# A change to a kernel

A Trainium2 kernel in raw Bass. Each change is traced through the code before it is run; then its result is given, and at the end why.

## The inputs

From the reference program:

~~~python
D_MODEL = 1024
BATCH = 1
SEQ = 512
DEPTH = 2
DEC_BATCH = 8
DEC_SEQ = 8
PAST_LEN = 1024
PAGE_SIZE = 128
N_A_LAYERS = DEPTH // 2
N_B_LAYERS = DEPTH - N_A_LAYERS
D_FF = 2816
CONV_WIDTH = 31
CONV_INNER = D_MODEL
GROUPS = ((128, 1), (512, 4), (2048, 16))
N_GROUPS = 3
HEADS_PER_GROUP = 8
HEAD_DIM = 64
ATTN_WIDTH = HEADS_PER_GROUP * HEAD_DIM
Q_WIDTH = N_GROUPS * ATTN_WIDTH
KV_WIDTH = N_GROUPS * 2 * ATTN_WIDTH
N_BUCKETS = 32
MAX_DISTANCE = 2048
QBLOCK = 128
EPS = 1e-6
NEG_INF = -1e30
kernel_name = "yoco_conformer_dilated_attn_step"
_drawn_inputs = setup_inputs
def setup_inputs(seed: int = 0) -> dict:
    key = jax.random.key(seed)
    ks = jax.random.split(key, 24)
    def nrm(k, shape, scale):
        return jax.random.normal(k, shape, jnp.float32) * scale
    def buf(w):
        return min(w, PAST_LEN)
    kvshape = (2, HEADS_PER_GROUP, HEAD_DIM)
    return {
        "x_prompt": nrm(ks[0], (BATCH, SEQ, D_MODEL), 1.0),
        "x_sample": nrm(ks[1], (DEC_BATCH, DEC_SEQ, D_MODEL), 1.0),
        "state_conv": nrm(ks[2], (N_A_LAYERS, DEC_BATCH, CONV_WIDTH - 1, CONV_INNER), 0.5),
        "cache_kv_w128": nrm(ks[3], (DEC_BATCH, buf(GROUPS[0][0])) + kvshape, 1.0),
        "cache_kv_w512": nrm(ks[4], (DEC_BATCH, buf(GROUPS[1][0])) + kvshape, 1.0),
        "cache_kv_w2048": nrm(ks[5], (DEC_BATCH, buf(GROUPS[2][0])) + kvshape, 1.0),
        "norms": 1.0 + nrm(ks[6], (DEPTH, 3, D_MODEL), 0.02),
        "ffn_w_in": nrm(ks[7], (DEPTH, 2, D_MODEL, 2 * D_FF), D_MODEL ** -0.5),
        "ffn_w_out": nrm(ks[8], (DEPTH, 2, D_FF, D_MODEL), D_FF ** -0.5),
        "conv_w_pw1": nrm(ks[9], (N_A_LAYERS, D_MODEL, 2 * CONV_INNER), D_MODEL ** -0.5),
        "conv_b_pw1": nrm(ks[10], (N_A_LAYERS, 2 * CONV_INNER), 0.02),
        "conv_w_dw": nrm(ks[11], (N_A_LAYERS, CONV_WIDTH, CONV_INNER), CONV_WIDTH ** -0.5),
        "conv_b_dw": nrm(ks[12], (N_A_LAYERS, CONV_INNER), 0.02),
        "conv_ln_g": 1.0 + nrm(ks[13], (N_A_LAYERS, CONV_INNER), 0.02),
        "conv_ln_b": nrm(ks[14], (N_A_LAYERS, CONV_INNER), 0.02),
        "conv_w_pw2": nrm(ks[15], (N_A_LAYERS, CONV_INNER, D_MODEL), CONV_INNER ** -0.5),
        "conv_b_pw2": nrm(ks[16], (N_A_LAYERS, D_MODEL), 0.02),
        "norm_kv": 1.0 + nrm(ks[17], (D_MODEL,), 0.02),
        "w_kv": nrm(ks[18], (D_MODEL, KV_WIDTH), D_MODEL ** -0.5),
        "attn_w_q": nrm(ks[19], (N_B_LAYERS, D_MODEL, Q_WIDTH), D_MODEL ** -0.5),
        "attn_w_o": nrm(ks[20], (N_B_LAYERS, ATTN_WIDTH, D_MODEL), ATTN_WIDTH ** -0.5),
        "rel_bias": nrm(ks[21], (N_BUCKETS, N_GROUPS * HEADS_PER_GROUP), 0.5),
        "norm_final": 1.0 + nrm(ks[22], (D_MODEL,), 0.02),
    }
def setup_inputs(seed=0):
    import zlib
    import numpy as np
    out = dict(_drawn_inputs(seed))
    spreads = {}
    factors = {'conv_ln_g': 4.029,
     'conv_ln_b': 4.637,
     'conv_b_pw2': 2.859,
     'norm_kv': 8.162,
     'norm_final': 8.045}
    for name, (base, spread) in spreads.items():
        noise = np.random.default_rng([zlib.crc32(name.encode()), seed]).standard_normal(out[name].shape)
        drawn = base * np.exp(spread * noise) if base else spread * noise
        out[name] = __import__('jax').numpy.asarray(drawn.astype(out[name].dtype))
    for name, factor in factors.items():
        out[name] = (out[name] * factor).astype(out[name].dtype)
    return out
~~~

## The kernel

This version passes the check below. Parts that the changes do not touch are left out, as marked.

~~~python
import concourse.bass as bass
from concourse import mybir
import numpy as np
f32, f32r = mybir.dt.float32, mybir.dt.float32r
ALU, ACT, AX = mybir.AluOpType, mybir.ActivationFunctionType, mybir.AxisListType
P = 128
D, FF, SEQ, NB, NT = 1024, 2816, 512, 8, 8
SMP = NB * NT
TOK = SEQ + SMP
HALF = TOK // 2
KD, KF = D // P, FF // P
CW = 31
CD = 5
CP = KD - CD
HEADS, HD, AW = 8, 64, 512
PAIRS = HEADS * HD // P
# ... lines 17 to 28 left out
C1, C2, C0, CN = 0, 512, 1024, 1152
SC = CN + 3 * NT
# ... lines 31 to 46 left out
def bias_onehots():
# ... lines 48 to 74 left out
    rows = np.zeros((NT, P), np.float32)
# ... lines 76 to 80 left out
class Steps:
    def __init__(self, engine, sem):
        self.engine, self.sem, self.n, self.i, self.per = engine, sem, 0, None, 0
    def mark(self, instruction):
        instruction.then_inc(self.sem, 1)
        self.n += 1
    def wait(self, back=0):
        at = self.n - back
        self.engine.wait_ge(self.sem, at if self.i is None else self.i * self.per + at)
    def loop(self, i, per):
        self.i, self.per, self.start = i, per, self.n
    def end(self, times):
        assert self.n - self.start == self.per, (self.n - self.start, self.per)
        self.n, self.i = self.start + self.per * times, None
def trunk_program(nc, I, O):
    sb0 = (nc.sbuf_usable_end - nc.sbuf_bytes_remaining + 63) // 64 * 64
    at = [sb0]
    def place(name, shape, dt=f32):
        t = nc.alloc_sbuf_tensor_at(name, shape, dt, offset=at[0])
        at[0] += (int(np.prod(shape[1:])) * 4 + 31) // 32 * 32
        return t
    xT = place("xT", [P, KD, 2, HALF])
    hH = place("hH", [P, KD, 2, HALF], f32r)
    hL = place("hL", [P, KD, 2, HALF], f32r)
    wst = place("wst", [P, 4, SLOT])
    wH = place("wH", [P, 2, SLOT], f32r)
    wL = place("wL", [P, 2, SLOT], f32r)
    rstd = place("rstd", [P, 2, HALF])
    par = place("par", [P, KD, NPAR])
    ident = place("ident", [P, P])
    ones = place("ones", [P, P])
    ta = place("ta", [P, 2, HALF])
    tb = place("tb", [P, 2, HALF])
    eps = place("eps", [P, 1])
    rstdT = place("rstdT", [P, 8])
    void = place("void", [P, 1])
    A0 = at[0]
    def region(*what):
        at[0] = A0
        got = [place(*w) for w in what]
        assert at[0] <= A_END, (what, at[0] - A0)
        return got
    A_END = nc.sbuf_usable_end
    actH, actL = region(("actH", [P, KF, 2, HALF], f32r), ("actL", [P, KF, 2, HALF], f32r))
    xr, parR, relE, relq, E1, E2, Ebad, sel, selm, Rsb, sbias0 = region(
        ("xr", [P, TT, D]), ("parR", [NPAR, D]), ("relE", [33, 24]), ("relq", [P, 24]), ("E1", [33, R_LEN]),
        ("E2", [P, 2, SC]), ("Ebad", [NT, SC]), ("sel", [P, 2, 3, P]), ("selm", [NT, P]), ("Rsb", [24, R_LEN]),
        ("sbias0", [P, SC]))
    UW = 30 + SEQ + NB * (30 + NT)
# ... lines 130 to 133 left out
    c_end = at[0]
    at[0] = A0 + 2 * 384
    tS = place("tS", [P, 2, 4 * SMP])
    diagH, diagL, uH, uL = [], [], [], []
    for slot, base in enumerate((c_end - 2 * KD * TOK * 4, sb0 + KD * TOK * 4)):
        at[0] = base
        diagH.append(place(f"diagH{slot}", [P, CW, P], f32r))
        diagL.append(place(f"diagL{slot}", [P, CW, P], f32r))
        uH.append(place(f"uH{slot}", [P, 30 + SEQ], f32r))
        uL.append(place(f"uL{slot}", [P, 30 + SEQ], f32r))
    kvst, = region(("kvst", [P, 2, TT, AW]))
    qT, oT, kin, vin, bT, qc, kT, sP, pT, oS, stat = region(
# ... lines 146 to 154 stand in the diff
    at[0] = H0
    kTs, sS, ptS, sbias = (place("kTs", [P, PAIRS, SC]), place("sS", [P, SC]), place("ptS", [P, 10, P]),
                           place("sbias", [P, SC]))
    assert at[0] <= H0 + 2 * KD * TOK * 4
    at[0] = H0
    yg, yst = place("yg", [P, KD, 2, HALF]), place("yst", [P, 2, D])
    assert at[0] <= H0 + 2 * KD * TOK * 4
    ps = nc.alloc_psum_tensor("ps", [P, 8, 512], f32)
    def pair(p):
        return ps[:, 2 * p:2 * p + 2, 0:HALF]
    def tile(t, k):
        return t[:, k] if isinstance(k, int) else t[:, bass.ds(k, 1)].rearrange("p o a b -> p (o a) b")
    def tokens(t, k=None):
        return (t[:] if k is None else tile(t, k)).rearrange("p a b -> p (a b)")
    def column(k, row):
        return par[:, k:k + 1, row] if isinstance(k, int) else par[:, bass.ds(k, 1), row]
    rvec = nc.dram_tensor("rvec", (24, R_LEN), f32, kind="Internal").ap()
    sbd = nc.dram_tensor("sbd", (P, SC), f32, kind="Internal").ap()
    kvs = nc.dram_tensor("kvs", (TOK, 6 * AW), f32, kind="Internal").ap()
    kvs3 = kvs.rearrange("t (g x) -> (t g) x", g=3)
    names = """par_in x_in bias_in st_in rvec_out sbd_out sbias_in kv_out0 kv_out1 kv_copy cache_copy state_copy
        conv_out y_out w_h w_ready pe_chunk wo_even evac x_ready h_h h_ready sq_ready ss_done std_ready ssT_done
# ... lines 177 to 183 stand in the diff
    FB = {f"ffn{n}_in": KF * n for n in range(4)}
    HB, hn = {}, 0
    for name, k in (("ffn0_in", 8), ("pw1", 8), ("pw2", 8), ("ffn1_in", 8), ("kv", 8), ("ffn2_in", 8), ("q", 8),
                    ("wo", 4), ("ffn3_in", 8)):
        HB[name] = hn
        hn += k
    XV = dict(ffn0_in=0, pw1=1, ffn1_in=2, kv=3, ffn2_in=3, q=4, ffn3_in=5, final=6)
    GAIN = dict(ffn0_in=NORM, pw1=NORM + 1, ffn1_in=NORM + 2, kv=NORM_KV, ffn2_in=NORM + 3, q=NORM + 4,
                ffn3_in=NORM + 5, final=NORM_F)
    AFTER = dict(ffn0_out="pw1", pw2="ffn1_in", ffn1_out="kv", ffn2_out="q", wo="ffn3_in", ffn3_out="final")
    ROUND = dict(ffn0_in=1, pw1=2, ffn1_in=3, ffn2_in=4, q=5, ffn3_in=6)
    ROUNDT = dict(kv=1, final=2)
# ... lines 196 to 198 left out
    for n in range(4):
        w_view[f"ffn{n}_in"] = I["ffn_w_in"][n // 2, n % 2].rearrange("(k p) n -> p k n", p=P)
        w_view[f"ffn{n}_out"] = I["ffn_w_out"][n // 2, n % 2].rearrange("(k p) n -> p k n", p=P)
    w_view["pw1"] = I["conv_w_pw1"][0].rearrange("(k p) n -> p k n", p=P)
    w_view["pw2"] = I["conv_w_pw2"][0].rearrange("(k p) n -> p k n", p=P)
    w_view["kv"] = I["w_kv"].rearrange("(k p) n -> p k n", p=P)
    w_view["q"] = I["attn_w_q"][0].rearrange("(k p) n -> p k n", p=P)
    w_view["wo"] = I["attn_w_o"][0].rearrange("(k p) n -> p k n", p=P)
    def chunk_source(sp, ph, i, s):
        w = w_view[ph]
        def at_col(x):
            return x if isinstance(x, int) else sp.snap(x)
        if ph.endswith("_in") or ph == "pw1":
            half = FF if ph != "pw1" else D
            return w[:, :, bass.ds(at_col(i * 2 * P + s // 2 * P + s % 2 * half), P)]
        if ph.endswith("_out"):
            return w[:, s % 2 * (KF // 2):(s % 2 + 1) * (KF // 2), bass.ds(at_col(i * 2 * P + s // 2 * P), P)]
        if ph in ("pw2", "q"):
            return w[:, :, bass.ds(at_col(i * 4 * P + s * P), P)]
        if ph == "kv":
            return w[:, 2 * s:2 * s + 2, bass.ds(at_col(i * AW), AW)]
        return w[:, :, bass.ds(at_col(i * 8 * P + s * 2 * P), 2 * P)]
    @block.sync
    def _(sp):
        sp.dma_start(parR[NORM:NORM + 6, :], I["norms"].rearrange("a b n -> (a b) n")).then_inc(S["par_in"], 16)
        sp.dma_start(parR[NORM_KV:NORM_KV + 1, :], I["norm_kv"][None, :]).then_inc(S["par_in"], 16)
        sp.dma_start(parR[NORM_F:NORM_F + 1, :], I["norm_final"][None, :]).then_inc(S["par_in"], 16)
        sp.dma_start(parR[B_PW1:B_PW1 + 2, :], I["conv_b_pw1"].rearrange("a (b n) -> (a b) n", b=2)
                     ).then_inc(S["par_in"], 16)
        for row, name in ((B_DW, "conv_b_dw"), (LN_G, "conv_ln_g"), (LN_B, "conv_ln_b"), (B_PW2, "conv_b_pw2")):
            sp.dma_start(parR[row:row + 1, :], I[name]).then_inc(S["par_in"], 16)
        sp.dma_start(parR[W_DW:NPAR, :], I["conv_w_dw"][0]).then_inc(S["par_in"], 16)
        sp.dma_start(xr[:, 0:4, :], I["x_prompt"][0].rearrange("(k p) n -> p k n", p=P)).then_inc(S["x_in"], 16)
        sp.dma_start(xr[0:SMP, 4, :], I["x_sample"].rearrange("b t n -> (b t) n")).then_inc(S["x_in"], 16)
# ... lines 233 to 240 left out
        sp.dma_start(relE[0:32, :], I["rel_bias"]).then_inc(S["bias_in"], 16)
        for q in range(4):
            sp.dma_start(relq[32 * q:32 * q + 32, :], I["rel_bias"]).then_inc(S["bias_in"], 16)
        sp.dma_start(E1[:], I["onehot"]).then_inc(S["bias_in"], 16)
        sp.dma_start(E2[:], I["onehot_sample"].rearrange("h p c -> p h c")).then_inc(S["bias_in"], 16)
        sp.dma_start(Ebad[:], I["unseen_sample"]).then_inc(S["bias_in"], 16)
        sp.dma_start(selm[:], I["unseen_rows"]).then_inc(S["bias_in"], 16)
# ... lines 248 to 250 left out
        def stream(ph, start=0):
# ... lines 252 to 255 left out
            else:
                with sp.Fori(start, n) as i:
# ... lines 258 to 262 left out
            chunk("pw1", 0, s)
        sp.wait_ge(S["pe_chunk"], CB["pw1"])
        sp.dma_start(stR[:], I["state_conv"][0].rearrange("(h b) t n -> (b t) h n", h=2)).then_inc(S["st_in"], 16)
        stream("pw1", 1)
        for ph in ("pw2", "ffn1_in", "ffn1_out", "kv", "ffn2_in", "ffn2_out", "q", "wo"):
            stream(ph)
        sp.wait_ge(S["rvec_out"], 16)
        sp.wait_ge(S["sbd_out"], 16)
        sp.wait_ge(S["kv_out0"], 16 * 6)
# ... lines 272 to 278 stand in the diff
                for kv, dst, sem in ((0, kin, "k_in"), (1, vin, "v_in")):
                    if kv and j and not g:
                        sp.wait_ge(S["pv_done"], 8 * j)
                    src = kvs[0:SEQ, (2 * g + kv) * AW + j * P:(2 * g + kv) * AW + (j + 1) * P]
                    src = src.rearrange("(k p) n -> p k n", p=P) if g == 0 else src.rearrange("(a r) n -> a r n", r=4)
                    sp.dma_start(dst[:, 4 * g:4 * g + 4, :], src).then_inc(S[sem], 16)
            if j:
                sp.wait_ge(S["s_evac"], 1 + 8 * j)
            for h2 in range(2):
                h = 2 * j + h2
                for g, (off, step, col, n) in enumerate(((0, 4, 0, T0W), (R0_LEN, 1, T0W, P),
                                                         (R0_LEN + R1_LEN, 1, T0W + P, P))):
                    src = bass.AP(rt, (8 * g + h) * R_LEN + off, [[step, P], [1, n]])
                    sp.dma_start(bT[:, h2, col:col + n], src).then_inc(S["b_in"], 16)
# ... lines 293 to 314 stand in the diff
        sp.wait_ge(S["cache_copy"], 16 * 24)
        sp.wait_ge(S["state_copy"], 16)
        sp.wait_ge(S["conv_out"], 16 * 9)
        for t in range(TT):
            sp.wait_ge(S["y_ready"], t + 1)
            if t < 4:
                sp.dma_start(O["y_prompt"][0, t * P:(t + 1) * P, :], yst[:, t % 2, :]).then_inc(S["y_out"], 16)
            else:
                sp.dma_start(O["y_sample"].rearrange("b t n -> (b t) n"), yst[0:SMP, t % 2, :]
# ... lines 324 to 326 left out
    def _(pool):
        me = Steps(pool, S["pool_self"])
        me.mark(nc.gpsimd.memset(ident[:], 0.0))
        me.wait()
        nc.gpsimd.affine_select(out=ident[:], in_=ident[:], compare_op=ALU.not_equal, fill=1.0, base=0,
                                pattern=[[-1, P]], channel_multiplier=1).then_inc(S["ident_ready"], 1)
        def squares(version):
            for k in range(KD):
                pool.wait_ge(S["x_ready"], KD * version + k + 1)
                if k == 0:
                    me.mark(nc.gpsimd.tensor_tensor(tokens(tb), tokens(xT, k), tokens(xT, k), ALU.mult))
                    continue
                me.mark(nc.gpsimd.tensor_tensor(tokens(ta), tokens(xT, k), tokens(xT, k), ALU.mult))
                me.wait()
                add = nc.gpsimd.tensor_tensor(tokens(tb), tokens(tb), tokens(ta), ALU.add)
                if k < KD - 1:
                    me.mark(add)
                    me.wait()
                else:
                    add.then_inc(S["sq_ready"], 1)
        def shift_cache(g, entries=range(NB), ph=None, start=0, every=0):
            for at_, b in enumerate(entries):
                if ph:
                    pool.wait_ge(S["pe_chunk"], CB[ph] + start + at_ * every)
                n = CACHE[g] - NT
                src = I[f"cache_kv_w{WIN[g]}"][b, NT:CACHE[g]].rearrange("t v h d -> t (v h d)")
                dst = O[f"kv{g}_sample"][b, 0:n].rearrange("t v h d -> t (v h d)")
                pool.dma_start(dst, src).then_inc(S["cache_copy"], 16)
# ... lines 355 to 359 left out
        pool.dma_start(O["conv_sample"][0, :, 0:CW - 1 - NT], I["state_conv"][0, :, NT:]).then_inc(S["state_copy"], 16)
        def diag_low(n):
            nc.gpsimd.tensor_tensor(diagL[n % 2][:], ident[:].rearrange("p (o c) -> p o c", o=1).broadcast_to([P, CW, P]),
                                    wdL[:, n, :].rearrange("p (k o) -> p k o", o=1).broadcast_to([P, CW, P]),
                                    ALU.mult).then_inc(S["diag_l"], 1)
# ... lines 365 to 368 left out
        def sample_taps(q):
# ... lines 370 to 383 left out
            for k in range(CW):
                if k < CW - 1:
                    if k:
                        me.wait()
                    product(k + 1)
                if k == 0:
                    me.wait(1)
                    nx = nc.gpsimd.tensor_tensor(
                        c, term(0), par[:, tiles, B_DW:B_DW + 1].broadcast_to([P, 4, SMP]), ALU.add)
                else:
                    me.wait(1 if k < CW - 1 else 0)
# ... lines 395 to 418 left out
        for n in range(6):
            pool.wait_ge(S["kv_evac"], 5 * n + 10)
            cols = slice(n * AW, (n + 1) * AW)
            out = S[f"kv_out{n % 2}"]
            pool.dma_start(kvs[0:SEQ, cols].rearrange("(k p) n -> p k n", p=P), kvst[:, n % 2, 0:4, :]).then_inc(out, 16)
            pool.dma_start(kvs[SEQ:TOK, cols], kvst[0:SMP, n % 2, 4, :]).then_inc(out, 16)
        pool.wait_ge(S["kv_out0"], 16 * 6)
        pool.wait_ge(S["kv_out1"], 16 * 6)
        for g in range(3):
            keep = min(WIN[g], SEQ)
            cols = slice(2 * g * AW, 2 * (g + 1) * AW)
            pool.dma_start(O[f"kv{g}_prompt"][0].rearrange("t v h d -> t (v h d)"), kvs[SEQ - keep:SEQ, cols]
                           ).then_inc(S["kv_copy"], 16)
            pool.dma_start(O[f"kv{g}_sample"][:, CACHE[g] - NT:].rearrange("b t v h d -> b t (v h d)"),
                           kvs[SEQ:TOK, cols].rearrange("(b t) n -> b t n", t=NT)).then_inc(S["kv_copy"], 16)
# ... lines 434 to 438 left out
    def _(act):
        me = Steps(act, S["act_self"])
        def split_high(c, s, size):
# ... lines 442 to 448 left out
            nc.scalar.copy(wH[:, s % 2, 0:size], wst[:, s, 0:size]).then_inc(S["w_h"], 1)
# ... lines 450 to 460 left out
        def std_tokens(ph):
            act.wait_ge(S["ssT_done"], ROUNDT[ph])
            nc.scalar.activation(rstdT[:, 0:4], ps[:, 6, 0:4], ACT.Sqrt, scale=1.0 / D, bias=eps[:, 0:1])
            nc.scalar.activation(rstdT[0:SMP, 4:5], ps[0:SMP, 6, 4:5], ACT.Sqrt, scale=1.0 / D,
                                 bias=eps[0:SMP, 0:1]).then_inc(S["stdT_ready"], 1)
        def ffn_in(ph):
            std(ph)
            n = CHUNKS[ph] // 4
            def body(i, last):
                for u in range(2):
# ... lines 471 to 474 left out
                    nc.scalar.activation(ta[:], ta[:], ACT.Silu).then_inc(S["silu_done"], 1)
                    split_high(i * 4 + (CB[ph] + 2 * u + 3), (2 * u + 3) % 4, size)
                    act.wait_ge(S["act_in"], f + (FB[ph] + 1))
                    nc.scalar.copy(tile(actH, f), tb[:]).then_inc(S["act_h"], 1)
# ... lines 479 to 499 left out
        for n, (a, b) in enumerate(((C1, C2), (C2, C0), (C0, SC))):
            nc.scalar.copy(sbias0[:, a:b], ps[:, 5 + n, 0:b - a]).then_inc(S["b_ev"], 1)
# ... lines 502 to 506 left out
        nc.scalar.copy(wdH[:], par[:, CD:KD, W_DW:NPAR]).then_inc(S["wd_h"], 1)
# ... lines 508 to 511 left out
        def u_high(n):
            act.wait_ge(S["u_ready"], CD + n + 1)
            nc.scalar.copy(uH[n % 2][:], ucat[:, CD + n, 0:30 + SEQ]).then_inc(S["uh_ready"], 1)
        def conv_out(n):
            act.wait_ge(S["conv_mm"], n + 1)
            nc.scalar.activation(tokens(cT, CD + n)[:, 0:SEQ], ps[:, 2 + n, :], ACT.Identity,
                                 bias=par[:, CD + n:CD + n + 1, B_DW]).then_inc(S["cp_ready"], 1)
        high = wdH[:].bitcast(f32)
        for ct in range(KD):
# ... lines 521 to 529 left out
            nc.scalar.activation(tb[:], tb[:], ACT.Sigmoid, bias=column(ct, B_PW1 + 1)).then_inc(S["glu_done"], 1)
# ... lines 531 to 542 left out
        for n in range(4):
            rows = 30 if n < 2 else SMP
# ... lines 545 to 547 left out
        for k in range(KD):
# ... lines 549 to 551 left out
            nc.scalar.activation((ta, tb)[k % 2][:], cT[:, k], ACT.Square).then_inc(S["csq_ready"], 1)
# ... lines 553 to 555 left out
        for k in range(KD):
            act.wait_ge(S["ln_in"], k + 1)
            me.mark(nc.scalar.activation(cT[:, k], cT[:, k], ACT.Silu, scale=par[:, k:k + 1, LN_G],
                                         bias=par[:, k:k + 1, LN_B]))
            me.wait()
            nc.scalar.copy(cH[:, k], cT[:, k]).then_inc(S["h_h"], 1)
# ... lines 562 to 568 left out
        std_tokens("kv")
        with act.Fori(0, 5) as i:
            for s in range(4):
                split_high(i * 4 + (CB["kv"] + 2 + s), (s + 2) % 4, SIZE["kv"])
        for s in range(4):
            split_high(CB["kv"] + 20 + 2 + s, (s + 2) % 4, SIZE["kv"] if s < 2 else NEXT_SIZE["kv"])
# ... lines 575 to 584 left out
        with act.Fori(0, PAIRS) as j:
            act.wait_ge(S["kt_tr"], j + 1)
            nc.scalar.copy(kT[:, 2, :], ps[:, 2, :]).then_inc(S["kt_a"], 1)
            def exp(u):
                act.wait_ge(S["sm_ready"], j * 8 + (u + 1))
                o = u % 2
                nc.scalar.activation(sP[:, o, :], sP[:, o, :], ACT.Exp, bias=stat[:, u:u + 1],
                                     accum_out=stat[:, 8 + u:9 + u]).then_inc(S["p_ready"], 1)
            exp(0)
            exp(1)
            for u in range(8):
                act.wait_ge(S["pt_done"], j * 8 + (u + 1))
                if u >= 2:
                    act.wait_ge(S["pv_done"], j * 8 + (u - 1))
                nc.scalar.copy(pT[:, u % 2, :], ps[:, 4:6, :].rearrange("p a b -> p (a b)")[:, 0:768]
# ... lines 600 to 624 stand in the diff
        for m in range(KD):
            if m % 2 == 0:
                c = m // 2 + 2
                split_high(CB["wo"] + c, c % 4, SIZE["wo"] if c < 4 else NEXT_SIZE["wo"])
            gain_high("ffn3_in", m)
        ffn_in("ffn3_in")
        ffn_out("ffn3_out")
        std_tokens("final")
    @block.vector
    def _(dve):
        me = Steps(dve, S["dve_self"])
# ... lines 636 to 641 left out
        def gain_low(ph, k):
# ... lines 643 to 645 left out
            nc.vector.scalar_tensor_tensor(tile(hL, k), tile(xT, k), column(k, GAIN[ph]), tile(hH, k).bitcast(f32),
                                           ALU.mult, ALU.subtract).then_inc(S["h_ready"], 1)
# ... lines 648 to 651 left out
        def invert_std(ph):
            dve.wait_ge(S["std_ready"], ROUND[ph])
            me.mark(nc.vector.reciprocal(rstd[:], rstd[:]))
            me.wait()
        def ffn_in(ph):
# ... lines 657 to 659 left out
            def body(i, last):
                for u in range(2):
                    f = i * 2 + u
                    size = NEXT_SIZE[ph] if last and u else SIZE[ph]
# ... lines 664 to 671 left out
                    nc.vector.tensor_tensor(tb[:], ta[:], tb[:], ALU.mult).then_inc(S["act_in"], 1)
# ... lines 673 to 722 left out
        me.wait()
        dve.wait_ge(S["bias_in"], 16 * 9)
        for tg in range(2):
            for t4 in range(4):
                t = 4 * tg + t4
                q = slice(32 * t4, 32 * t4 + 32)
                dst = sel[q, tg, :, :].rearrange("p g (j x) -> p g j x", j=PAIRS)[:, :, :, t:t + NT + 1:NT]
# ... lines 730 to 748 left out
        def taps(n):
            for x in range(done[0], min(done[0] + n, CD * CW)):
# ... lines 751 to 755 left out
                else:
                    me.wait()
# ... lines 758 to 766 left out
        for ct in range(KD):
# ... lines 768 to 782 left out
            nc.vector.scalar_tensor_tensor(
                us[:, ct, :, 30:30 + NT], a[:, SEQ:TOK].rearrange("p (b t) -> p b t", b=NB), w,
                g[:, SEQ:TOK].rearrange("p (b t) -> p b t", b=NB), ALU.add, ALU.mult).then_inc(S["u_ready"], 1)
# ... lines 786 to 800 left out
        me.wait()
        dve.wait_ge(S["cc_ready"], KD)
        for k in range(KD):
            nc.vector.tensor_tensor(cT[:, k], cT[:, k], rstd[:], ALU.mult).then_inc(S["ln_in"], 1)
# ... lines 805 to 816 left out
        nc.vector.reciprocal(rstdT[0:SMP, 4:5], rstdT[0:SMP, 4:5]).then_inc(S["kv_evac"], 5)
        me.wait()
        dve.wait_ge(S["kv_evac"], 5)
        for n in range(6):
            for s in range(4):
                c = 4 * n + s + 2
                if s == 3:
                    if n >= 2:
                        dve.wait_ge(S[f"kv_out{n % 2}"], 32 * (n // 2))
                    dve.wait_ge(S["pe_chunk"], CB["kv"] + 4 * n + 4)
                    for t in range(TT):
                        r = P if t < 4 else SMP
                        nc.vector.tensor_scalar(kvst[0:r, n % 2, t, :], ps[0:r, t, :], rstdT[0:r, t:t + 1], None,
                                                ALU.mult).then_inc(S["kv_evac"], 1)
# ... lines 831 to 836 left out
        for c in range(12):
            split_low(CB["q"] + c + 2, (c + 2) % 4, SIZE["q"] if c < 10 else NEXT_SIZE["q"])
            dve.wait_ge(S["pe_chunk"], CB["q"] + c + 1)
            nc.vector.tensor_tensor(qT[:, c, :].rearrange("p (a b) -> p a b", a=2), pair((2 + c) % 4), rstd[:],
                                    ALU.mult).then_inc(S["evac"], 1)
        dve.wait_ge(S["evac"], MB["q"] + 12 + 4)
        nc.vector.memset(void[:], 0.0).then_inc(S["s_evac"], 1)
        qp = qT[:, :, 0:SEQ].rearrange("p (g j) (a r) -> p g j r a", g=3, r=4)
        def bias_max(j, u):
            r, h2, o = u // 2, u % 2, u % 2
# ... lines 847 to 849 left out
            nc.vector.scalar_tensor_tensor(sP[:, o, 0:SEQ], ps[:, 2 * o, :], HD ** -0.5,
                                           bT[:, h2, 3 - r:3 - r + SEQ], ALU.mult, ALU.add)
            nc.vector.scalar_tensor_tensor(sP[:, o, SEQ:768], ps[:, 2 * o + 1, 0:256], HD ** -0.5,
                                           bT[:, h2, T0W:], ALU.mult, ALU.add).then_inc(S["s_evac"], 1)
            dve.wait_ge(S["s_evac"], j * 8 + (u + 2))
            me.mark(nc.vector.reduce_max(stat[:, 16 + u:17 + u], sP[:, o, :], AX.X))
            me.wait()
            nc.vector.tensor_scalar(stat[:, u:u + 1], stat[:, 16 + u:17 + u], -1.0, None, ALU.mult
                                    ).then_inc(S["sm_ready"], 1)
        with dve.Fori(0, PAIRS) as j:
            me.loop(j, 16)
            for g in range(3):
                src = qp[:, g, bass.ds(j, 1)].rearrange("p o r a -> p (o r) a")
# ... lines 863 to 871 left out
            for u in range(8):
# ... lines 873 to 875 left out
                dve.wait_ge(S["pv_done"], j * 8 + (u + 1))
                me.mark(nc.vector.reciprocal(stat[:, 24 + u:25 + u], stat[:, 8 + u:9 + u]))
                me.wait()
                nc.vector.tensor_scalar(oS[:, u // 2, HD * o:HD * (o + 1)], ps[:, 6 + o, 0:HD],
                                        stat[:, 24 + u:25 + u], None, ALU.mult).then_inc(S["o_evac"], 1)
            dve.wait_ge(S["ot_done"], j + 1)
            ot = tokens(oT, j)[:, 0:SEQ].rearrange("p (a r) -> p r a", r=4)
            nc.vector.tensor_copy(ot, ps[:, 4, :].rearrange("p (r a) -> p r a", r=4)[:, :, ::-1]
                                  ).then_inc(S["ot_ready"], 1)
# ... lines 885 to 939 stand in the diff
        for m in range(KD):
            residual("wo", m, CB["wo"] + m // 2, m % 2, 1.0)
            if m % 2 == 1:
                c = m // 2 + 2
                split_low(CB["wo"] + c, c % 4, SIZE["wo"] if c < 4 else NEXT_SIZE["wo"])
            gain_low("ffn3_in", m)
        ffn_in("ffn3_in")
        ffn_out("ffn3_out")
        dve.wait_ge(S["stdT_ready"], 2)
        me.mark(nc.vector.reciprocal(rstdT[:, 0:4], rstdT[:, 0:4]))
        me.mark(nc.vector.reciprocal(rstdT[0:SMP, 4:5], rstdT[0:SMP, 4:5]))
        me.wait()
        me.wait(1)
        for t in range(TT):
# ... lines 954 to 957 left out
            nc.vector.tensor_scalar(yst[0:r, t % 2, :], ps[0:r, 2 * (t % 2):2 * (t % 2) + 2, :].rearrange(
                "p a b -> p (a b)"), rstdT[0:r, t:t + 1], None, ALU.mult).then_inc(S["y_ready"], 1)
    @block.tensor
    def _(pe):
# ... lines 962 to 969 left out
        def square_sum():
            for t in range(2):
                nx = nc.tensor.matmul(ps[:, 2 + t, 0:HALF], ones[:], tb[:, t, :], start=True, stop=True)
            return nx
        def square_sum_tokens():
            t_ = tokens(tb)
# ... lines 976 to 979 left out
        def in_phase(ph, squared=False):
            n, cb, mb = CHUNKS[ph] // 4, CB[ph], MB[ph]
            def body(i, first):
                for s in range(4):
# ... lines 984 to 993 left out
                    if first and s == 0 and not squared:
                        pe.wait_ge(S["sq_ready"], XV[ph] + 1)
# ... lines 996 to 1039 left out
        def sample_bias(out, a, b, g, step=1):
# ... lines 1041 to 1053 left out
        for k in range(KD):
# ... lines 1055 to 1060 left out
            if k == 0:
                pe.wait_ge(S["sq_ready"], XV["pw1"] + 1)
# ... lines 1063 to 1081 left out
        def mean_of(k, last=False):
# ... lines 1083 to 1130 left out
        pe.wait_ge(S["sq_ready"], XV["kv"] + 1)
        square_sum_tokens()
        for k in range(KD):
            pe.wait_ge(S["h_ready"], HB["kv"] + k + 1)
        hHf, hLf = hH[:].rearrange("p k a b -> p k (a b)"), hL[:].rearrange("p k a b -> p k (a b)")
        with pe.Fori(0, 6) as n:
            for s in range(4):
                pe.wait_ge(S["w_ready"], n * 4 + (CB["kv"] + s + 1))
# ... lines 1139 to 1155 left out
        with pe.Fori(0, PAIRS) as j:
            pe.wait_ge(S["k_in"], j * 48 + 48)
            pe.wait_ge(S["s_evac"], j * 8 + 1)
            for x in range(12):
                nx = nc.tensor.transpose(ps[:, x // 4, x % 4 * P:(x % 4 + 1) * P], kin[:, x, :], ident[:])
# ... lines 1161 to 1164 left out
            def scores(u):
                r, h2, o = u // 2, u % 2, u % 2
                q = slice(HD * h2, HD * (h2 + 1))
# ... lines 1168 to 1177 left out
            for u in range(8):
                r, h2, o = u // 2, u % 2, u % 2
                pe.wait_ge(S["p_ready"], j * 8 + (u + 1))
                for x in range(6):
                    nx = nc.tensor.transpose(ps[:, 4 + x // 4, x % 4 * P:(x % 4 + 1) * P],
                                             sP[:, o, x * P:(x + 1) * P], ident[:])
# ... lines 1184 to 1186 left out
                pe.wait_ge(S["pt_ready"], j * 8 + (u + 1))
                if u >= 2:
                    pe.wait_ge(S["o_evac"], j * 8 + (u - 1))
                for x in range(6):
                    v = vin[:, x if x < 4 else 4 * (x - 3) + r, HD * h2:HD * (h2 + 1)]
                    nx = nc.tensor.matmul(ps[:, 6 + o, 0:HD], pT[:, o, x * P:(x + 1) * P], v, start=x == 0,
                                          stop=x == 5)
                nx.then_inc(S["pv_done"], 1)
            pe.wait_ge(S["o_evac"], j * 8 + 8)
# ... lines 1196 to 1257 stand in the diff
            if m >= 2:
                pe.wait_ge(S["x_ready"], KD * XV["ffn3_in"] + m - 1)
            for k in range(PAIRS):
                if m == 0:
                    pe.wait_ge(S["h_ready"], HB["wo"] + k + 1)
                cols = slice(k * 2 * P + m % 2 * P, k * 2 * P + m % 2 * P + P)
                nx = split_mm(halves(m % 2), wH[:, s % 2, cols], wL[:, s % 2, cols], oH[:, k], oL[:, k], k == 0,
                              k == PAIRS - 1)
            nx.then_inc(S["wo_even" if m % 2 == 0 else "pe_chunk"], 1)
        in_phase("ffn3_in")
        out_phase("ffn3_out", "ffn3_in")
        pe.wait_ge(S["sq_ready"], XV["final"] + 1)
# ... lines 1270 to 1273 left out
        for t in range(TT):
# ... lines 1275 to 1277 left out
            for k in range(KD):
                nx = nc.tensor.transpose(ps[0:r, 2 * (t % 2) + k // 4, k % 4 * P:(k % 4 + 1) * P],
                                         ygf[:, k, t * P:t * P + r], ident[:])
            nx.then_inc(S["yt"], 1)
    block_cm.__exit__(None, None, None)
_OUTS = (("y_prompt", (1, SEQ, D)), ("y_sample", (NB, NT, D)), ("conv_prompt", (1, 1, CW - 1, D)),
         ("conv_sample", (1, NB, CW - 1, D)), ("kv0_prompt", (1, 128, 2, HEADS, HD)),
         ("kv0_sample", (NB, 128, 2, HEADS, HD)), ("kv1_prompt", (1, SEQ, 2, HEADS, HD)),
         ("kv1_sample", (NB, 512, 2, HEADS, HD)), ("kv2_prompt", (1, SEQ, 2, HEADS, HD)),
         ("kv2_sample", (NB, PAST, 2, HEADS, HD)))
# ... lines 1288 to 1299 left out
~~~

## The check

Each version is built for the chip and then run in the instruction-level simulator with its race detector on. The run must end, and the outputs must be finite and agree with the reference within bounds. A version can fail by a data race, a semaphore race, a deadlock, NaN or inf, wrong values, a read of memory that it has not written, or a refusal by the build. The simulator fills memory that was never written with NaN and refuses most reads of bytes that still belong to an earlier tile. The race detector takes semaphore waits and drains, with what follows from them, as order. Queue order serves between TensorE's matmuls and transposes, except in the row-tile case below; on another engine it does not order a compute instruction's write after an earlier compute instruction's read, whatever the distance. It also counts as data races, when nothing orders them, two engines on one PSUM bank and 32-partition quadrant, reads included; two matmuls from different row tiles of one tiling mode into one bank and quadrant; and two Pool instructions in which different Q7 cores both read or both write the same 16 partitions, the cores being counted from each operand's start partition. A wait on an engine's compute instruction covers its earlier compute instructions. Most reads of SBUF or PSUM bytes last written under another tensor's name are refused, padding included.

## Change 1, to the kernel above

~~~diff
--- before.py
+++ after.py
@@ -146,9 +146,13 @@
         ("qT", [P, 12, TOK]), ("oT", [P, PAIRS, 2, HALF]), ("kin", [P, 12, P]), ("vin", [P, 12, P]),
         ("bT", [P, 2, T0W + 2 * P]), ("qc", [P, 3, 4, P]), ("kT", [P, 3, SEQ]), ("sP", [P, 2, 768]),
         ("pT", [P, 2, 768]), ("oS", [P, 4, P]), ("stat", [P, 32]))
+    kcA = place("kcA", [P, 9, AW])
+    assert at[0] <= A_END
     at[0] = A0 + (12 * TOK + PAIRS * TOK) * 4
-    kc, vc = place("kc", [P, 9, AW]), place("vc", [P, 9, AW])
-    qs, kn, vn, stS = place("qs", [P, 12, 32]), place("kn", [24, AW]), place("vn", [24, AW]), place("stS", [P, 4])
+    kcB, vc = place("kcB", [P, 9, AW]), place("vc", [P, 9, AW])
+    qs, vn, stS, oSs = place("qs", [P, 12, 32]), place("vn", [24, AW]), place("stS", [P, 4]), place("oSs", [P, P])
+    kc = (kcA, kcB)
+    kn = [t[0:24].rearrange("p a b -> p (a b)")[:, 0:AW] for t in (ta, tb)]
     assert at[0] <= A_END
     oH, oL = region(("oH", [P, PAIRS, 2, HALF], f32r), ("oL", [P, PAIRS, 2, HALF], f32r))
     H0 = sb0 + KD * TOK * 4
@@ -177,7 +181,7 @@
         stdT_ready silu_done act_in act_h act_ready ident_ready consts_ready par_t par_ready x_t b_mm b_ev sel_ready
         glu_done st_t st_ready u_ready u_t u_ev c_ready mu_mm cc_ready csq_ready var_mm lnstd_ready ln_in
         kv_evac wd_h wd_ready diag_h diag_l uh_ready ul_ready ul7_ready conv_mm cp_ready cs_ready un_ready q_ready k_in v_in b_in kt_tr kt_d kt_a qc_ready s_done s_evac sm_ready p_ready pt_done pt_ready
-        pv_done o_evac ot_done ot_ready kc_in vc_in ktr ktd kta ss_mm sm2 p2 pn ptr_d ptr_a ptr_mm pv2 o2
+        pv_done o_evac ot_done ot_ready kc_in0 kc_in1 vc_in ktr ktd kta ss_mm sm2 p2 os_ready ot2 ptr_d ptr_a ptr_mm pv2 o2
         yg_ready yt y_ready dve_self act_self pool_self""".split()
     S = {n: nc.alloc_semaphore(n) for n in names}
     w_in = [nc.alloc_semaphore(f"w_in{s}") for s in range(4)]
@@ -272,7 +276,21 @@
         sp.wait_ge(S["kv_out1"], 16 * 6)
         sp.wait_ge(S["pe_chunk"], CB["q"])
         rt = rvec.tensor
+        c512 = I["cache_kv_w512"].rearrange("b (k p) v h d -> b p k v (h d)", p=P)
+        c128 = I["cache_kv_w128"].rearrange("b p v h d -> b p v (h d)")
+        c2048 = I["cache_kv_w2048"].rearrange("b (k m t) v h d -> b k m t v (h d)", k=4, t=16)
+        def cache_rows(b, kv):
+            dst, new, sem = ((kc[b % 2], kn[b % 2], f"kc_in{b % 2}"), (vc, vn[:], "vc_in"))[kv]
+            sp.dma_start(dst[:, 0:4, :], c512[b, :, :, kv, :]).then_inc(S[sem], 16)
+            for k in range(4):
+                sp.dma_start(dst[:, 4 + k, :], c2048[b, k, :, 0:NT, kv, :]).then_inc(S[sem], 16)
+            sp.dma_start(dst[:, 8, :], c128[b, :, kv, :]).then_inc(S[sem], 16)
+            r0 = (SEQ + NT * b) * 3
+            sp.dma_start(new, kvs3[r0:r0 + 24, kv * AW:(kv + 1) * AW]).then_inc(S[sem], 16)
         for j in range(PAIRS):
+            if j == 2:
+                sp.wait_ge(S["sq_ready"], 5)
+                cache_rows(0, 0)
             if j:
                 sp.wait_ge(S["kt_tr"], j)
             for g in range(3):
@@ -293,22 +311,14 @@
         sp.wait_ge(S["pe_chunk"], CB["wo"])
         sp.dma_start(sbias[:], sbd).then_inc(S["sbias_in"], 16)
         sp.wait_ge(S["ot_ready"], PAIRS)
-        c512 = I["cache_kv_w512"].rearrange("b (k p) v h d -> b p k v (h d)", p=P)
-        c128 = I["cache_kv_w128"].rearrange("b p v h d -> b p v (h d)")
-        c2048 = I["cache_kv_w2048"].rearrange("b (k m t) v h d -> b k m t v (h d)", k=4, t=16)
-        for b in range(NB):
-            for kv, dst, new, sem in ((0, kc, kn, "kc_in"), (1, vc, vn, "vc_in")):
-                if b and kv == 0:
-                    sp.wait_ge(S["ktr"], 12 * b)
-                if b and kv == 1:
-                    sp.wait_ge(S["pv2"], b)
-                sp.dma_start(dst[:, 0:4, :], c512[b, :, :, kv, :]).then_inc(S[sem], 16)
-                for k in range(4):
-                    sp.dma_start(dst[:, 4 + k, :],
-                                 c2048[b, k, :, 0:NT, kv, :]).then_inc(S[sem], 16)
-                sp.dma_start(dst[:, 8, :], c128[b, :, kv, :]).then_inc(S[sem], 16)
-                r0 = (SEQ + NT * b) * 3
-                sp.dma_start(new[:], kvs3[r0:r0 + 24, kv * AW:(kv + 1) * AW]).then_inc(S[sem], 16)
+        cache_rows(1, 0)
+        cache_rows(0, 1)
+        for b in range(1, NB):
+            if b < NB - 1:
+                sp.wait_ge(S["ktr"], 12 * b)
+                cache_rows(b + 1, 0)
+            sp.wait_ge(S["pv2"], b)
+            cache_rows(b, 1)
         stream("ffn3_in")
         stream("ffn3_out")
         sp.wait_ge(S["kv_copy"], 16 * 6)
@@ -600,25 +610,30 @@
                                ).then_inc(S["pt_ready"], 1)
                 if u < 6:
                     exp(u + 2)
-        def kt_copies(b):
-            for g in range(1, 12, 2):
-                act.wait_ge(S["ktr"], b * 12 + (g + 1))
+        def kt_copies(i, u, groups):
+            for g in groups:
+                act.wait_ge(S["ktr"], i * 24 + (12 * u + g + 1))
                 jj, x = divmod(g, 3)
                 a, n = ((C1, 512), (C2, 512), (C0, SC - C0))[x]
                 nc.scalar.copy(kTs[:, jj, a:a + n], ps[:, (3, 4, 5, 7)[g % 4], 0:n]).then_inc(S["kta"], 1)
-        def sample_body(b, last):
-            act.wait_ge(S["sm2"], b + 1)
-            nc.scalar.activation(sS[:], sS[:], ACT.Exp, bias=stS[:, 0:1], accum_out=stS[:, 1:2]).then_inc(S["p2"], 1)
-            if not last:
-                kt_copies(b + 1)
-            for x in range(2):
-                act.wait_ge(S["ptr_mm"], b * 3 + (x + 1))
-                nc.scalar.copy(ptS[:, 4 * x:4 * x + 4, :].rearrange("p a b -> p (a b)"), ps[:, 3 + x, :]
-                               ).then_inc(S["ptr_a"], 1)
-        kt_copies(0)
-        with act.Fori(0, NB - 1) as b:
-            sample_body(b, False)
-        sample_body(NB - 1, True)
+        early, late = (0, 1, 2, 3), (8, 9)
+        def sample_body(i, last):
+            for u in range(2):
+                if not (last and u):
+                    kt_copies(i, u + 1, early)
+                act.wait_ge(S["sm2"], i * 2 + (u + 1))
+                nc.scalar.activation(sS[:], sS[:], ACT.Exp, bias=stS[:, 0:1], accum_out=stS[:, 1:2]
+                                     ).then_inc(S["p2"], 1)
+                if not (last and u):
+                    kt_copies(i, u + 1, late)
+                for x in range(2):
+                    act.wait_ge(S["ptr_mm"], i * 6 + (3 * u + x + 1))
+                    nc.scalar.copy(ptS[:, 4 * x:4 * x + 4, :].rearrange("p a b -> p (a b)"), ps[:, 3 + x, :]
+                                   ).then_inc(S["ptr_a"], 1)
+        kt_copies(0, 0, early + late)
+        with act.Fori(0, NB // 2 - 1) as i:
+            sample_body(i, False)
+        sample_body(NB // 2 - 1, True)
         act.wait_ge(S["o2"], NB)
         for k in range(PAIRS):
             nc.scalar.copy(oH[:, k], oT[:, k]).then_inc(S["h_h"], 1)
@@ -885,55 +900,56 @@
             me.end(PAIRS)
         me.mark(nc.vector.memset(qs[:], 0.0))
         oTf = oT[:].rearrange("p j a b -> p j (a b)")
-        def queries(b):
+        def queries(i, u):
             for h2 in range(2):
                 q = slice(HD * h2, HD * (h2 + 1))
-                col = (SEQ + NT * b) if isinstance(b, int) else b * NT + SEQ
-                nx = nc.vector.tensor_copy(qs[q, :, NT * h2:NT * (h2 + 1)], qT[q, :, bass.ds(col, NT)])
+                nx = nc.vector.tensor_copy(qs[q, :, NT * h2:NT * (h2 + 1)],
+                                           qT[q, :, bass.ds(i * (2 * NT) + (SEQ + NT * u), NT)])
             nx.then_inc(S["q_ready"], 1)
-        def kt_copies(b):
-            for g in range(0, 12, 2):
-                dve.wait_ge(S["ktr"], b * 12 + (g + 1))
+        def kt_copies(i, u):
+            for g in (4, 5, 6, 7, 10, 11):
+                dve.wait_ge(S["ktr"], i * 24 + (12 * u + g + 1))
                 jj, x = divmod(g, 3)
                 a, n = ((C1, 512), (C2, 512), (C0, SC - C0))[x]
                 nc.vector.tensor_copy(kTs[:, jj, a:a + n], ps[:, (3, 4, 5, 7)[g % 4], 0:n]).then_inc(S["ktd"], 1)
-        def sample_body(b, last):
-            dve.wait_ge(S["ss_mm"], b + 1)
-            nc.vector.scalar_tensor_tensor(sS[:, 0:C0], ps[:, 0:2, :].rearrange("p a b -> p (a b)"), HD ** -0.5,
-                                           sbias[:, 0:C0], ALU.mult, ALU.add)
-            me.mark(nc.vector.scalar_tensor_tensor(sS[:, C0:SC], ps[:, 2, 0:SC - C0], HD ** -0.5, sbias[:, C0:SC],
-                                                   ALU.mult, ALU.add))
-            me.wait()
-            me.mark(nc.vector.reduce_max(stS[:, 2:3], sS[:], AX.X))
-            me.wait()
-            nc.vector.tensor_scalar(stS[:, 0:1], stS[:, 2:3], -1.0, None, ALU.mult).then_inc(S["sm2"], 1)
-            if not last:
-                queries(b + 1)
-            dve.wait_ge(S["p2"], b + 1)
-            me.mark(nc.vector.reciprocal(stS[:, 3:4], stS[:, 1:2]))
-            me.wait()
-            nc.vector.tensor_scalar(sS[:], sS[:], stS[:, 3:4], None, ALU.mult).then_inc(S["pn"], 1)
-            if not last:
-                kt_copies(b + 1)
-            dve.wait_ge(S["ptr_mm"], b * 3 + 3)
-            nc.vector.tensor_copy(ptS[:, 8, :], ps[:, 5, 0:P])
-            nc.vector.tensor_copy(ptS[0:24, 9, :], ps[0:24, 5, P:2 * P]).then_inc(S["ptr_d"], 1)
-            dve.wait_ge(S["pv2"], b + 1)
-            for h2 in range(2):
-                q = slice(HD * h2, HD * (h2 + 1))
-                col = (SEQ + NT * b) if isinstance(b, int) else b * NT + SEQ
-                o = oTf[q, :, bass.ds(col, NT)]
-                nx = nc.vector.tensor_copy(o, ps[q, 6, 0:P].rearrange("p (j x) -> p j x", j=PAIRS)[:, :, NT * h2:NT * (h2 + 1)])
-            nx.then_inc(S["o2"], 1)
+        def sample_body(i, last):
+            for u in range(2):
+                dve.wait_ge(S["ss_mm"], i * 2 + (u + 1))
+                nc.vector.scalar_tensor_tensor(sS[:, 0:C0], ps[:, 0:2, :].rearrange("p a b -> p (a b)"), HD ** -0.5,
+                                               sbias[:, 0:C0], ALU.mult, ALU.add)
+                me.mark(nc.vector.scalar_tensor_tensor(sS[:, C0:SC], ps[:, 2, 0:SC - C0], HD ** -0.5, sbias[:, C0:SC],
+                                                       ALU.mult, ALU.add))
+                me.wait()
+                me.mark(nc.vector.reduce_max(stS[:, 2:3], sS[:], AX.X))
+                me.wait()
+                nc.vector.tensor_scalar(stS[:, 0:1], stS[:, 2:3], -1.0, None, ALU.mult).then_inc(S["sm2"], 1)
+                if not (last and u):
+                    queries(i, u + 1)
+                    kt_copies(i, u + 1)
+                dve.wait_ge(S["p2"], i * 2 + (u + 1))
+                me.mark(nc.vector.reciprocal(stS[:, 3:4], stS[:, 1:2]))
+                dve.wait_ge(S["ptr_mm"], i * 6 + (3 * u + 3))
+                nc.vector.tensor_copy(ptS[:, 8, :], ps[:, 5, 0:P])
+                nc.vector.tensor_copy(ptS[0:24, 9, :], ps[0:24, 5, P:2 * P]).then_inc(S["ptr_d"], 1)
+                dve.wait_ge(S["pv2"], i * 2 + (u + 1))
+                me.wait()
+                nc.vector.tensor_scalar(oSs[:], ps[:, 6, 0:P], stS[:, 3:4], None, ALU.mult).then_inc(S["os_ready"], 1)
+                dve.wait_ge(S["ot2"], i * 2 + (u + 1))
+                for h2 in range(2):
+                    q = slice(HD * h2, HD * (h2 + 1))
+                    o = oTf[q, :, bass.ds(i * (2 * NT) + (SEQ + NT * u), NT)]
+                    nx = nc.vector.tensor_copy(o, ps[q, 6, 2 * P:3 * P].rearrange("p (j x) -> p j x", j=PAIRS)[
+                        :, :, NT * h2:NT * (h2 + 1)])
+                nx.then_inc(S["o2"], 1)
         dve.wait_ge(S["sbias_in"], 16)
         me.wait()
-        queries(0)
-        kt_copies(0)
-        with dve.Fori(0, NB - 1) as b:
-            me.loop(b, 3)
-            sample_body(b, False)
-            me.end(NB - 1)
-        sample_body(NB - 1, True)
+        queries(0, 0)
+        kt_copies(0, 0)
+        with dve.Fori(0, NB // 2 - 1) as i:
+            me.loop(i, 6)
+            sample_body(i, False)
+            me.end(NB // 2 - 1)
+        sample_body(NB // 2 - 1, True)
         dve.wait_ge(S["o2"], NB)
         for k in range(PAIRS):
             low_of("wo", oL, oT, oH, k)
@@ -1196,62 +1212,66 @@
             for r in range(4):
                 nx = nc.tensor.transpose(ps[:, 4, r * P:(r + 1) * P], oS[:, r, :], ident[:])
             nx.then_inc(S["ot_done"], 1)
-        def transposes(b):
-            pe.wait_ge(S["kc_in"], b * 112 + 112)
+        def transposes(i, u):
+            o = u % 2
+            pe.wait_ge(S[f"kc_in{o}"], (i + u // 2) * 112 + 112)
             for g in range(12):
                 j, x = divmod(g, 3)
                 bank = (3, 4, 5, 7)[g % 4]
-                if g >= 4:
-                    pe.wait_ge(S["ktd" if g % 2 == 0 else "kta"], b * 6 + (g // 2 - 1))
+                if 4 <= g < 8:
+                    pe.wait_ge(S["kta"], i * 12 + (6 * u + g - 3))
+                elif g >= 8:
+                    pe.wait_ge(S["ktd"], i * 12 + (6 * u + g - 7))
                 cols = slice(j * P, (j + 1) * P)
                 if x < 2:
                     for k in range(4):
-                        nx = nc.tensor.transpose(ps[:, bank, k * P:(k + 1) * P], kc[:, 4 * x + k, cols], ident[:])
+                        nx = nc.tensor.transpose(ps[:, bank, k * P:(k + 1) * P], kc[o][:, 4 * x + k, cols], ident[:])
                 else:
-                    nc.tensor.transpose(ps[:, bank, 0:P], kc[:, 8, cols], ident[:])
-                    nx = nc.tensor.transpose(ps[:, bank, P:P + 24], kn[:, cols], ident[0:24, 0:24])
+                    nc.tensor.transpose(ps[:, bank, 0:P], kc[o][:, 8, cols], ident[:])
+                    nx = nc.tensor.transpose(ps[:, bank, P:P + 24], kn[o][:, cols], ident[0:24, 0:24])
                 nx.then_inc(S["ktr"], 1)
-        def sample_body(b, last):
-            pe.wait_ge(S["q_ready"], b + 1)
-            pe.wait_ge(S["ktd"], b * 6 + 6)
-            pe.wait_ge(S["kta"], b * 6 + 6)
-            for j in range(PAIRS):
-                rows = slice(32 * j, 32 * j + 32)
-                for bank, g, a, n in ((0, 1, C1, 512), (1, 2, C2, 512), (2, 0, C0, P)):
-                    nx = nc.tensor.matmul(ps[rows, bank, 0:n], qs[:, 4 * g + j, :], kTs[:, j, a:a + n],
-                                          start=True, stop=True, tile_position=(0, 32 * j))
-                for g in range(3):
-                    nx = nc.tensor.matmul(ps[rows, 2, P + g:P + 24:3], qs[:, 4 * g + j, :], kTs[:, j, CN + g:SC:3],
-                                          start=True, stop=True, tile_position=(0, 32 * j))
-            nx.then_inc(S["ss_mm"], 1)
-            if not last:
-                transposes(b + 1)
-            pe.wait_ge(S["pn"], b + 1)
-            if not last:
-                pe.wait_ge(S["ktd"], b * 6 + 12)
-                pe.wait_ge(S["kta"], b * 6 + 12)
-            for k in range(10):
-                n = P if k < 9 else 24
-                nx = nc.tensor.transpose(ps[0:n, 3 + k // 4, k % 4 * P:(k % 4 + 1) * P], sS[:, k * P:k * P + n],
-                                         ident[:])
-                if k in (3, 7, 9):
-                    nx.then_inc(S["ptr_mm"], 1)
-            pe.wait_ge(S["vc_in"], b * 112 + 112)
-            pe.wait_ge(S["ptr_a"], b * 2 + 2)
-            pe.wait_ge(S["ptr_d"], b + 1)
-            for j in range(PAIRS):
-                cols = slice(j * P, (j + 1) * P)
+        def sample_body(i, last):
+            for u in range(2):
+                pe.wait_ge(S["q_ready"], i * 2 + (u + 1))
+                pe.wait_ge(S["ktd"], i * 12 + (6 * u + 6))
+                pe.wait_ge(S["kta"], i * 12 + (6 * u + 6))
+                for bank, g, a, b, c, step in (
+                        (0, 1, C1, C2, 0, 1), (1, 2, C2, C0, 0, 1), (2, 0, C0, CN, 0, 1),
+                        (2, 0, CN, SC, P, 3), (2, 1, CN + 1, SC, P + 1, 3), (2, 2, CN + 2, SC, P + 2, 3)):
+                    for j in range(PAIRS):
+                        nx = nc.tensor.matmul(ps[32 * j:32 * j + 32, bank, c:c + b - a:step], qs[:, 4 * g + j, :],
+                                              kTs[:, j, a:b:step], start=True, stop=True, tile_position=(0, 32 * j))
+                nx.then_inc(S["ss_mm"], 1)
+                if not (last and u):
+                    transposes(i, u + 1)
+                pe.wait_ge(S["p2"], i * 2 + (u + 1))
+                if not (last and u):
+                    pe.wait_ge(S["ktd"], i * 12 + (6 * u + 12))
+                    pe.wait_ge(S["kta"], i * 12 + (6 * u + 12))
                 for k in range(10):
-                    a = vc[:, k, cols] if k < 9 else vn[:, cols]
                     n = P if k < 9 else 24
-                    nx = nc.tensor.matmul(ps[:, 6, 32 * j:32 * j + 32], a, ptS[0:n, k, 32 * j:32 * j + 32],
-                                          start=k == 0, stop=k == 9)
-            nx.then_inc(S["pv2"], 1)
+                    nx = nc.tensor.transpose(ps[0:n, 3 + k // 4, k % 4 * P:(k % 4 + 1) * P], sS[:, k * P:k * P + n],
+                                             ident[:])
+                    if k in (3, 7, 9):
+                        nx.then_inc(S["ptr_mm"], 1)
+                pe.wait_ge(S["vc_in"], i * 224 + (112 * u + 112))
+                pe.wait_ge(S["ptr_a"], i * 4 + (2 * u + 2))
+                pe.wait_ge(S["ptr_d"], i * 2 + (u + 1))
+                for k in range(10):
+                    n = P if k < 9 else 24
+                    for j in range(PAIRS):
+                        cols = slice(j * P, (j + 1) * P)
+                        a = vc[:, k, cols] if k < 9 else vn[:, cols]
+                        nx = nc.tensor.matmul(ps[32 * j:32 * j + 32, 6, 0:P], ptS[0:n, k, 32 * j:32 * j + 32], a,
+                                              start=k == 0, stop=k == 9, tile_position=(0, 32 * j))
+                nx.then_inc(S["pv2"], 1)
+                pe.wait_ge(S["os_ready"], i * 2 + (u + 1))
+                nc.tensor.transpose(ps[:, 6, 2 * P:3 * P], oSs[:], ident[:]).then_inc(S["ot2"], 1)
         pe.wait_ge(S["ot_ready"], PAIRS)
-        transposes(0)
-        with pe.Fori(0, NB - 1) as b:
-            sample_body(b, False)
-        sample_body(NB - 1, True)
+        transposes(0, 0)
+        with pe.Fori(0, NB // 2 - 1) as i:
+            sample_body(i, False)
+        sample_body(NB // 2 - 1, True)
         for m in range(KD):
             s = m // 2
             pe.wait_ge(S["w_ready"], CB["wo"] + s + 1)
~~~

### Trace

1. The diff, hunk by hunk.
- Layout: adds `kcA` after `stat`. The overlay at `A0 + (12*TOK + PAIRS*TOK)*4` becomes `kcB, vc, qs, vn, stS, oSs`. `kn` becomes two views of `ta` and `tb`.
- Semaphores: `kc_in` splits into `kc_in0/1`; `pn` goes; `os_ready` and `ot2` come.
- SP: adds `cache_rows`, loads K of entry 0 at j=2, and has a new load order.
- ACT: copies groups 0-3 early and 8, 9 late; two entries per trip.
- DVE: copies groups 4-7, 10, 11; normalises after PV into `oSs`; copies to `oTf` from bank 6 columns 256:384.
- PE: new waits, score order by bank, PV with P^T stationary, transpose of `oSs` into bank 6.

2. Space, in bytes past A0. `qT` is 27648 and `oT` 9216, giving 36864. `kin` ends at 43008 and `vin` at 49152. `T0W` is left out; the slice `3 - r:3 - r + SEQ` needs at least 515. With 516, `bT` ends at 55328, `qc` 61472, `kT` 67616, `sP` 73760, `pT` 79904, `oS` 81952, `stat` 82080. `kcA` adds 18432, ending at 100512. `actH` and `actL` together take 22\*576\*4\*2 = 101376 and already fit under `A_END`, so `kcA` fits with 864 to spare, provided `T0W` is at most 624. Overlay: `kcB` to 55296, `vc` 73728, `qs` 75264, `vn` 77312, `stS` 77344, `oSs` 77856. That stays below 82080, so `kcA` is not overlaid by it.

3. Is `kcA` free at j=2? Earlier users of those bytes include `actL`, last read by PE in ffn2_out. SP has already passed `sp.wait_ge(S["pe_chunk"], CB["q"])`, which covers those reads. The attention tensors end below it. Closed.

4. Is `kn[0]` (`ta[0:24]`, first 512 of 576 floats) free then? Pool's `squares(4)` is the visible user; its last add increments `sq_ready`. Versions 0..4 make five, and `XV["q"]`=4 gives the same 5 on PE. `wait_ge(S["sq_ready"], 5)` therefore covers Pool's read of `ta`. The printed attention lines name neither `ta` nor `tb`; unprinted ones cannot be judged. `kn[1]` in `tb` is loaded only after `ot_ready` reaches 4, which follows PE's q-phase square sum. Later writers such as `squares(5)` wait on `x_ready` of the wo phase, behind all transposes. The view is contiguous, [24, 512], starts at partition 0, and is read under the name of its own tensor.

5. Loads. Each `cache_rows` makes 1+4+1+1 = 7 DMAs, 112. PE `transposes(i, u)`:
- (0,0) needs `kc_in0` 112, entry 0.
- (0,1) needs `kc_in1` 112, entry 1.
- (0,2) needs `kc_in0` 224, entry 2.
- (3,1) needs `kc_in1` 448, the fourth odd load, entry 7.

Could two loads on one semaphore be in flight together? Entry 2 is issued after `ktr` >= 12, which follows PE's wait for `kc_in0` 112 and its reads of `kcA` and `kn[0]`. At b=6, `ktr` >= 72 frees entry 5's buffer for entry 7. `vc` of entry b waits for `pv2` >= b, and PE wants `i*224 + 112u + 112`; the last is 896, eight loads. The DMA page of the Trainium skill warns that two in-flight DMAs sharing a semaphore can satisfy a partial wait; every wait here asks for the full total of issued loads.

6. Overlay of `kcB`, `vc`, `vn`, `qs`, `stS`, `oSs` on attention buffers: SP writes after `ot_ready` >= 4, which follows PE's last reads (`ot_done`) and, through them, ACT's exps and copies. DVE's `qs` memset follows its own wait on `ot_done`. `oSs` is wholly written before PE reads it.

7. Transpose banks (3,4,5,7)[g%4]. g=4 reuses bank 3 of g=0, copied by ACT: `kta` >= 6b+1. g=7 needs 6b+4, ACT's fourth copy, g=3. g=8 needs `ktd` >= 6b+1, DVE's g=4; g=11 needs 6b+4, g=7. Groups 0-3 of b+1 follow PE's full `ktd` and `kta` 6b+6. P^T of entry b-1 in banks 3-5 was drained under `ptr_a` and `ptr_d` before its PV. Copies cover twelve distinct groups, six per engine. Closed.

8. ACT now copies early groups before waiting on `sm2`. Could it overwrite `kTs` while scores of b still read it? The copy waits for `ktr` >= 12(b+1)+1, an increment by a transpose after all scores of b on PE, and a wait on an engine's compute instruction covers its earlier compute instructions. DVE's copies also follow `ss_mm`.

9. Deadlock over one trip. PE: scores, transposes 0-3, then 4-7 upon ACT's early copies, then 8-11 upon DVE's 4-7. ACT's early copies need only PE. DVE raises `sm2` before `kt_copies`, and its copies 10, 11 need transposes that depend on its own 4-7, not on ACT's late pair. ACT then passes `sm2`, raises `p2`, and copies 8, 9. PE passes `p2`, `ktd`, `kta`. Then P^T, copies, PV, `pv2`, `os_ready`, `ot2`. No cycle. In the first call ACT's 8, 9 need DVE's copies, which need only `sbias_in` and transposes. In the last trip, u=1 skips copies and waits on all three engines alike.

10. Counters. `me` marks per entry: second score op, `reduce_max`, `reciprocal`; 3\*2 = 6 = `me.loop(i, 6)`, ended with 3 trips. Middle trip i=1, u=1: `ss_mm` 4, `ptr_mm` 12, `ptr_a` 8, `ptr_d` 4, all for entry 3. The last, i=3, u=1: `pv2` 8, `ptr_mm` 24, `ktd` 48.

11. Scores. Slices: 128:152:3, then c=129 with b-a=23 giving 129:152:3, then 130:152:3; eight columns each, against `CN+g:SC:3`, eight. Values match the old pairs of g and column. `start=True` clears only bits of bank times quadrant, as the PSUM page of the Trainium skill states, so earlier columns keep their data.

12. PV. Output quadrant j of bank 6, K=128 or 24, M=32, N=128. Four groups are open at once, but each in its own quadrant; the same PSUM page calls groups in different quadrants of one bank independent. Each begins at k=0. Column positions match output partitions 32j, and all use row position 0. Values: row 32j+8·h2+t holds pair j's 128 dims; dividing by that row's sum is right since `stS` is per row. The transpose puts dims on partitions and 32j+x on columns; the copy takes rows of h2 and x=8·h2+t. Matches the old result. Removing `pn` leaves `sS` unnormalised, and PE waits on `p2`, after exp.

13. Hazards on small tensors. `stS[:,3:4]` is rewritten after its old reader: `os_ready` reached PE and returned as `ot2`, which DVE awaited. `me.wait()` stands before the `tensor_scalar` that reads it. `stS[:,1:2]` is rewritten by ACT after `sm2` of b+1, later than DVE's reciprocal. `sS` is rewritten after `ptr_mm` of b. `oSs` is rewritten after `ot2`.

14. Bank 6. PE's transpose into it follows `os_ready`, so DVE's read is over. Does the next PV overtake DVE's `oTf` copies? No PE wait names `o2`. But PV of b+1 waits on `p2` of b+1, ACT raised that after `sm2` of b+1, and DVE raised that after its copies of b. Ordered, hence no bank conflict.

15. Weighing: no fault appears in the printed lines. The riskiest new accesses are `kn[0]` in `ta` during attention, closed by `sp.wait_ge(S["sq_ready"], 5)` for the visible user, and the bank 6 reuse, closed by `pe.wait_ge(S["p2"], i * 2 + (u + 1))`. Remaining doubt lies in unprinted users of `ta` and in `T0W`. The forecast is that the version passes.

Verdict before the run: it passes the check (chance of passing: 88 in 100).

### Result

The version passed the check.

## Why change 1 passed

A near version failed with a semaphore race:

~~~text
SemaphoreRace: PE (I-9283) waits for semaphore $182 kc_in >= 112, which can be met by SP (I-639) (incremented it to 112) and also by SP (I-673) (incremented it to 128): on hardware the wait may pass after either.
~~~

From that version to this one:

~~~diff
--- before.py
+++ after.py
@@ -182,5 +182,5 @@
         glu_done st_t st_ready u_ready u_t u_ev c_ready mu_mm cc_ready csq_ready var_mm lnstd_ready ln_in
         kv_evac wd_h wd_ready diag_h diag_l uh_ready ul_ready ul7_ready conv_mm cp_ready cs_ready un_ready q_ready k_in v_in b_in kt_tr kt_d kt_a qc_ready s_done s_evac sm_ready p_ready pt_done pt_ready
-        pv_done o_evac ot_done ot_ready kc_in vc_in ktr ktd kta ss_mm sm2 p2 os_ready ot2 ptr_d ptr_a ptr_mm pv2 o2
+        pv_done o_evac ot_done ot_ready kc_in0 kc_in1 vc_in ktr ktd kta ss_mm sm2 p2 os_ready ot2 ptr_d ptr_a ptr_mm pv2 o2
         yg_ready yt y_ready dve_self act_self pool_self""".split()
     S = {n: nc.alloc_semaphore(n) for n in names}
@@ -281,5 +281,5 @@
         c2048 = I["cache_kv_w2048"].rearrange("b (k m t) v h d -> b k m t v (h d)", k=4, t=16)
         def cache_rows(b, kv):
-            dst, new, sem = ((kc[b % 2], kn[b % 2], "kc_in"), (vc, vn[:], "vc_in"))[kv]
+            dst, new, sem = ((kc[b % 2], kn[b % 2], f"kc_in{b % 2}"), (vc, vn[:], "vc_in"))[kv]
             sp.dma_start(dst[:, 0:4, :], c512[b, :, :, kv, :]).then_inc(S[sem], 16)
             for k in range(4):
@@ -1215,5 +1215,5 @@
         def transposes(i, u):
             o = u % 2
-            pe.wait_ge(S["kc_in"], i * 224 + (112 * u + 112))
+            pe.wait_ge(S[f"kc_in{o}"], (i + u // 2) * 112 + 112)
             for g in range(12):
                 j, x = divmod(g, 3)
~~~

The easiest place to break is the completion count of the K loads. `cache_rows(0, 0)` is now issued at `j == 2`, and `cache_rows(1, 0)` after `ot_ready` reaches 4. PE starts `transposes(0, 0)` on that same `ot_ready` count, so entry 1's load can be in flight before PE has waited for entry 0.

In the near version both loads raise `kc_in`. Seven DMAs of 16 make 112, and the eighth makes 128. The message names exactly this: PE's wait for 112 can be met by I-639 (to 112) or I-673 (to 128). I-673 is likely the first DMA of entry 1.

Here `f"kc_in{b % 2}"` gives each buffer its own semaphore. Entry 2 returns to `kc_in0` only after `sp.wait_ge(S["ktr"], 12 * b)` with b=1, which follows PE's wait for 112. Entry 3 returns to `kc_in1` only after `ktr` >= 24. In the kernel before the change, one `kc_in` sufficed because SP waited for `ktr` >= 12·b before every later K load.

The deciding rule is in the message and agrees with the DMA page of the Trainium skill: two DMAs in flight on one semaphore can satisfy a wait before the earlier one has landed. The near version was not run on a chip.

The trace in hindsight. The forecast was right. Step 5 decided it: it asked whether two loads on one semaphore could be in flight together, and closed that with entry 2 issued after `ktr` >= 12 and entry 7 after `ktr` >= 72. The near run shows that this was a real risk. Step 2 assumed `T0W` = 516, which is not printed, and step 4 could not see unprinted users of `ta`; the pass settles both for the build and the simulator. Step 15 ranked `kn[0]` and bank 6 above the semaphore split.

To carry over. When a load is moved ahead into a second buffer, check whether the next load on the same semaphore is ordered after the consumer's wait for the first, or after the first's own increments; if it is ordered after neither and the consumer does not wait for the total of both, order it so or give each in-flight buffer its own semaphore.
